# Hybrid trunk of mLSTM, convolution module and two gated feed-forward blocks

A Trainium2 kernel in Tile, and a series of changes to it. Each change is traced through the code, then its result is given.

The kernel keeps the residual stream of 512 tokens and 1024 channels in `xall`, as eight slices of 128 channels, and runs an mLSTM mixer, a feed-forward block, a convolution module and a second feed-forward block with the final norm. The projection weights come in by DMA through `wraw`, are split into a high and a low part in `wsp`, and each product with them is three matmuls accumulated in one PSUM bank. The vector, scalar and GpSimd engines do the norms, gates, depthwise taps and activations. The 31-tap convolution is shared out: channel blocks 0, 2 and 4 mainly on `V`, block 1 on `A` and `G`, and blocks 3, 5, 6 and 7 as Toeplitz matmuls. Order comes from dependencies tracked per tile, from slots that are given at a tile's first write, and from a few explicit `issue_after` edges.

## The inputs

The reference program's inputs, by name, type and shape:

~~~text
x: float32 [1, 512, 1024]
norm_mix: float32 [2, 1024]
norm_ffn: float32 [2, 1024]
norm_final: float32 [1024]
m_w_in: float32 [1, 1024, 3080]
m_conv_w: float32 [1, 4, 1024]
m_conv_b: float32 [1, 1024]
m_b_gates: float32 [1, 8]
m_head_norm: float32 [1, 1024]
m_w_out: float32 [1, 1024, 1024]
c_w_in: float32 [1, 1024, 2048]
c_b_in: float32 [1, 2048]
c_dw_w: float32 [1, 31, 1024]
c_dw_b: float32 [1, 1024]
c_ln_g: float32 [1, 1024]
c_ln_b: float32 [1, 1024]
c_w_out: float32 [1, 1024, 1024]
c_b_out: float32 [1, 1024]
f_w_up: float32 [2, 1024, 5632]
f_conv_w: float32 [2, 3, 5632]
f_conv_b: float32 [2, 5632]
f_w_down: float32 [2, 2816, 1024]
~~~

## The kernel

This version passes the check below.

~~~python
import numpy as np
from contextlib import ExitStack
import concourse.bass as bass
import concourse.tile as tile
from concourse import mybir
from concourse.masks import make_identity
from concourse._compat import with_exitstack
F32 = mybir.dt.float32
F32R = mybir.dt.float32r
AF = mybir.ActivationFunctionType
ALU = mybir.AluOpType
P = 128
T = 512
D = 1024
KD = D // P
FF = 2816
NF = FF // P
NH = 4
DV = 256
NTB = T // P
CK = 31
EPS = 1e-6
QSCALE = 128.0 ** -0.5
NEG = -1.0e30
NPH = 4
NTAU = T // NPH
NJ = (CK + 2 * NPH - 3) // NPH
GR = 68
_COLS = {}
_off = 0
for _n, _w in [("norm_mix", 16), ("norm_ffn", 16), ("norm_final", 8), ("mconv_w", 32),
               ("mconv_b", 8), ("head_norm", 8), ("c_b_in", 16), ("dw_w", 8 * CK),
               ("dw_b", 8), ("ln_g", 8), ("ln_b", 8), ("c_b_out", 8),
               ("fconv_w", 2 * 44 * 3), ("fconv_b", 88), ("b_gates", 1)]:
    _COLS[_n] = _off
    _off += _w
NPAR = _off
@with_exitstack
def hybrid_trunk(ctx, tc, x_in, par_in, tph_in, wg_in, wv_in, wqk_in, wo_in, mout_in, cin_in,
                 cout_in, up_in, down_in, out):
    nc = tc.nc
    V, A, G, PE = nc.vector, nc.scalar, nc.gpsimd, nc.tensor
    const = ctx.enter_context(tc.tile_pool(name="const", bufs=1))
    wraw = ctx.enter_context(tc.tile_pool(name="wraw", bufs=4))
    wsp = ctx.enter_context(tc.tile_pool(name="wsp", bufs=3))
    work = ctx.enter_context(tc.tile_pool(name="work", bufs=1))
    psum = ctx.enter_context(tc.tile_pool(name="psum", bufs=6, space=bass.MemoryType.PSUM))
    psms = ctx.enter_context(tc.tile_pool(name="psms", bufs=2, space=bass.MemoryType.PSUM))
    uid = [0]
    def nm(s):
        uid[0] += 1
        return f"{s}_{uid[0]}"
    def bank():
        return psum.tile([P, T], F32, tag="mm", name=nm("mm"))
    def small():
        return psms.tile([P, T], F32, tag="ms", name=nm("ms"))
    par = const.tile([P, NPAR], F32, name="par")
    nc.scalar.dma_start(out=par[:, :16], in_=par_in[:, :16])
    def pcol(name, i):
        o = _COLS[name] + i
        return par[:, o : o + 1]
    xall = const.tile([P, KD, T], F32, name="xall")
    xt = [xall[:, m, :] for m in range(KD)]
    ident = const.tile([P, P], F32, name="ident")
    make_identity(nc, ident)
    ones = const.tile([P, P], F32, name="ones")
    G.memset(ones, 1.0)
    invd = const.tile([P, P], F32, name="invd")
    G.memset(invd, 1.0 / D)
    onesr = const.tile([P, P], F32R, name="onesr")
    A.copy(onesr, ones)
    invdr = const.tile([P, P], F32R, name="invdr")
    A.copy(invdr, invd)
    mhalf = const.tile([P, 4], F32, name="mhalf")
    G.memset(mhalf, -0.5)
    seq = []
    for h in range(2):
        for u in range(4):
            seq.append((wv_in[h, u], 1024))
        if h == 0:
            seq.append((wg_in, KD * 36))
    for what in "q0 o0 o1 q1 o2 o3 q2 o4 q3 o5 o6 o7".split():
        i = int(what[1])
        if what[0] == "q":
            seq += [(wqk_in[i], 1024), (wqk_in[4 + i], 1024)]
        else:
            seq.append((wo_in[i], 1024))
    for m in range(8):
        seq.append((mout_in[m], 1024))
    def ffn_units(l):
        for j in range(NF):
            seq.append((up_in[l, j], 1024))
            seq.append((up_in[l, NF + j], 1024))
        for m in range(8):
            for k0, k1 in ((0, 8), (8, 16), (16, 22)):
                seq.append((down_in[l, m, :, k0 * P : k1 * P], (k1 - k0) * P))
    ffn_units(0)
    for j in range(8):
        seq += [(cin_in[j], 1024), (cin_in[8 + j], 1024)]
    for m in range(8):
        seq.append((cout_in[m], 1024))
    ffn_units(1)
    st = {"dma": 0, "split": 0, "get": 0}
    raws, splits = {}, {}
    def feed_to(ndma, nsplit):
        while st["dma"] < min(ndma, len(seq)):
            i = st["dma"]
            ap, n = seq[i]
            r = wraw.tile([P, 1024], F32, tag="wr", name=f"wr{i}")
            nc.sync.dma_start(out=r[:, :n], in_=ap)
            raws[i] = r
            st["dma"] += 1
        while st["split"] < min(nsplit, len(seq)):
            i = st["split"]
            n = seq[i][1]
            r = raws.pop(i)
            hi = wsp.tile([P, 1024], F32R, tag="wh", name=f"wh{i}")
            lo = wsp.tile([P, 1024], F32R, tag="wl", name=f"wl{i}")
            st["last"] = A.copy(hi[:, :n], r[:, :n])
            V.tensor_tensor(out=lo[:, :n], in0=r[:, :n], in1=hi[:, :n], op=ALU.subtract)
            splits[i] = (hi, lo)
            st["split"] += 1
    def next_unit():
        i = st["get"]
        feed_to(i + 4, i + 2)
        st["get"] += 1
        return splits.pop(i)
    def mm3(ps, lh, ll, rh, rl, start, stop):
        PE.matmul(ps, lh, rh, start=start, stop=False)
        PE.matmul(ps, lh, rl, start=False, stop=False)
        PE.matmul(ps, ll, rh, start=False, stop=stop)
    xh = [None] * KD
    xl = [None] * KD
    class Norm:
        acc = None
    def norm_split(m, g):
        x = xt[m]
        xh[m] = const.tile([P, T], F32R, tag=f"xh{m}", name=nm(f"xh{m}"))
        xl[m] = const.tile([P, T], F32R, tag=f"xl{m}", name=nm(f"xl{m}"))
        A.mul(xh[m], x, g)
        V.scalar_tensor_tensor(out=xl[m], in0=x, scalar=g, in1=xh[m].bitcast(F32),
                               op0=ALU.mult, op1=ALU.subtract)
    def norm_prep(nrm, m, g):
        norm_split(m, g)
        norm_sq(nrm, m, slice(0, T))
    def norm_sq(nrm, m, c):
        if m == 0 and c.start == 0:
            nrm.acc = work.tile([P, T], F32, tag="acc", name=nm("acc"))
        if m == 0:
            A.activation(nrm.acc[:, c], xt[m][:, c], AF.Square)
            return
        sq = work.tile([P, T], F32, tag="tmp", name=nm("sq"), bufs=4)
        A.activation(sq[:, c], xt[m][:, c], AF.Square)
        e = G if m < KD - 1 else V
        e.tensor_tensor(out=nrm.acc[:, c], in0=nrm.acc[:, c], in1=sq[:, c], op=ALU.add)
    def blocks(t, c):
        return t[:, c].rearrange("p (a b) -> p a b", b=P)
    def to_rows(src, c, tag):
        nb = (c.stop - c.start) // P
        dg = work.tile([P, T], F32, tag="tmp", name=nm("dg"), bufs=4)
        V.tensor_tensor(out=blocks(dg, c), in0=src,
                        in1=ident[:].unsqueeze(1).to_broadcast([P, nb, P]), op=ALU.mult)
        r4 = work.tile([P, NTB], F32, tag=tag, name=nm(tag))
        V.tensor_reduce(out=r4[:, :nb], in_=blocks(dg, c), op=ALU.add, axis=mybir.AxisListType.X)
        return r4
    def from_rows(r4, nb, pb):
        hl = work.tile([P, 2, NTB], F32R, tag="hl", name=nm("hl"))
        V.tensor_copy(hl[:, 0, :nb], r4[:, :nb])
        V.tensor_tensor(out=hl[:, 1, :nb], in0=r4[:, :nb], in1=hl[:, 0, :nb], op=ALU.subtract)
        for i in range(2):
            dg = work.tile([P, NTB, P], F32R, tag="tmp", name=nm("dgr"), bufs=4)
            v = V.tensor_tensor(out=dg[:, :nb], in0=ident[:].unsqueeze(1).to_broadcast([P, nb, P]),
                            in1=hl[:, i, :nb].bitcast(F32).unsqueeze(2).to_broadcast([P, nb, P]),
                            op=ALU.mult)
            PE.matmul(pb, onesr, dg[:, :nb].rearrange("p a b -> p (a b)"), start=i == 0, stop=i == 1)
        return v
    def col_mean(ps, t, c, w):
        h = work.tile([P, T], F32R, tag="tmp", name=nm("ch"), bufs=4)
        l = work.tile([P, T], F32R, tag="tmp", name=nm("cl"), bufs=4)
        A.copy(h[:, c], t[:, c])
        V.tensor_tensor(out=l[:, c], in0=t[:, c], in1=h[:, c], op=ALU.subtract)
        PE.matmul(ps, w, h[:, c], start=True, stop=False)
        PE.matmul(ps, w, l[:, c], start=False, stop=True)
    def rsqrt4(r4, nb, tag):
        o4 = work.tile([P, NTB], F32, tag=tag, name=nm(tag))
        G.tensor_tensor(out=o4[:, :nb], in0=r4[:, :nb], in1=mhalf[:, :nb], op=ALU.pow)
        return o4
    def row_sums(ps, t, c, w, start, stop):
        nb = (c.stop - c.start) // P
        for b in range(nb):
            s = slice(c.start + b * P, c.start + (b + 1) * P)
            PE.matmul(ps[:, 2 * b : 2 * b + 2], t[:, s], w[:, :2], start=start and b == 0,
                      stop=stop and b == nb - 1)
    def norm_rows(nrm, c):
        n = c.stop - c.start
        ps = small()
        col_mean(ps[:, :n], nrm.acc, c, invdr)
        r4 = to_rows(ps[:, :n].rearrange("p (a b) -> p a b", b=P), c, "ms4")
        V.tensor_scalar(out=r4[:, : n // P], in0=r4[:, : n // P], scalar1=EPS, scalar2=None,
                        op0=ALU.add)
        return rsqrt4(r4, n // P, "rs4")
    hooks = []
    def run_hook():
        if hooks:
            hooks.pop(0)()
    def norm_finish(nrm):
        def first():
            rs["mid"] = norm_rows(nrm, slice(0, T))
        def second():
            rs["r4"] = rs["mid"]
            pb = small()
            from_rows(rs["r4"], NTB, pb)
            rs["b"] = work.tile([P, T], F32, tag="rsb", name=nm("rsb"))
            A.copy(rs["b"], pb)
        hooks.extend([first, second])
    rs = {}
    nrm = Norm()
    first = wraw.tile([P, 1024], F32, tag="wr", name="wr0")
    for c in range(2):
        cs = slice(c * T, c * T + T)
        nc.sync.dma_start(out=first[:, cs], in_=seq[0][0][:, cs])
        nc.sync.dma_start(out=xt[c], in_=x_in[c])
    for m in range(2, KD):
        nc.sync.dma_start(out=xt[m], in_=x_in[m])
    hi = wsp.tile([P, 1024], F32R, tag="wh", name="wh0")
    lo = wsp.tile([P, 1024], F32R, tag="wl", name="wl0")
    for c in range(2):
        cs = slice(c * T, c * T + T)
        A.copy(hi[:, cs], first[:, cs])
        V.tensor_tensor(out=lo[:, cs], in0=first[:, cs], in1=hi[:, cs], op=ALU.subtract)
        norm_split(c, pcol("norm_mix", c))
    splits[0] = (hi, lo)
    st["dma"] = st["split"] = 1
    feed_to(2, 1)
    nc.scalar.dma_start(out=par[:, 16:], in_=par_in[:, 16:])
    for m in range(2, 4):
        norm_split(m, pcol("norm_mix", m))
    feed_to(4, 2)
    for m in range(4, KD):
        norm_split(m, pcol("norm_mix", m))
    feed_to(4, 3)
    with tc.issue_after(st["last"].ins):
        for m in range(KD):
            norm_sq(nrm, m, slice(0, T))
    norm_finish(nrm)
    mctx = ExitStack()
    mp = mctx.enter_context(tc.tile_pool(name="mlstm", bufs=1))
    fm = mp.tile([P, 5 * P], F32, name="fm")
    G.memset(fm, NEG)
    G.affine_select(out=fm[:, P : 2 * P], in_=fm[:, P : 2 * P], pattern=[[1, P]], base=0,
                    channel_multiplier=-1, compare_op=ALU.not_equal, fill=0.0)
    self_ = mp.tile([GR, 2 * NH, P], F32, tag="hn", name="self", bufs=2)
    G.memset(self_, 0.0)
    for b, base in ((0, -64), (NH, -32 + NH)):
        G.affine_select(out=self_[:, b : b + NH, :], in_=self_[:, b : b + NH, :],
                        pattern=[[1, NH], [0, P]], base=64 if b == 0 else 32,
                        channel_multiplier=-1, compare_op=ALU.not_equal, fill=1.0)
    sel = mp.tile([GR, 2 * NH, P], F32R, name="sel")
    A.copy(sel, self_)
    st4 = mp.tile([GR, T], F32, name="st4")
    G.memset(st4, 0.0)
    VW = DV + 2
    vh = [mp.tile([P, NTB, VW], F32R, tag=f"vgh{h}", name=f"vh{h}") for h in range(NH)]
    vl = [mp.tile([P, NTB, VW], F32R, tag=f"vgl{h}", name=f"vl{h}") for h in range(NH)]
    for h in range(NH):
        V.memset(vh[h][:, :, DV:VW].bitcast(F32), 1.0)
        V.memset(vl[h][:, :, DV:VW].bitcast(F32), 0.0)
    def v_pair(hp):
        pv = [bank() for _ in range(NTB)]
        for u in range(4):
            wh, wl = next_unit()
            for kk in range(2):
                k = 2 * u + kk
                c = slice(kk * T, (kk + 1) * T)
                for tb in range(NTB):
                    s = slice(tb * P, (tb + 1) * P)
                    mm3(pv[tb], xh[k][:, s], xl[k][:, s], wh[:, c], wl[:, c], k == 0, k == KD - 1)
                if k >= 6:
                    run_hook()
        return pv
    def v_store(hp, pv):
        for tb in range(NTB):
            for i in range(2):
                h = 2 * hp + i
                o = vh[h][:, tb, :DV]
                src = pv[tb][:, i * DV : (i + 1) * DV]
                A.mul(o, src, rs["r4"][:, tb : tb + 1])
                V.scalar_tensor_tensor(out=vl[h][:, tb, :DV], in0=src,
                                       scalar=rs["r4"][:, tb : tb + 1], in1=o.bitcast(F32),
                                       op0=ALU.mult, op1=ALU.subtract)
    pv = v_pair(0)
    wgh, wgl = next_unit()
    pg = small()
    for k in range(KD):
        c = slice(k * 36, (k + 1) * 36)
        mm3(pg[:36, :], wgh[:, c], wgl[:, c], xh[k], xl[k], k == 0, k == KD - 1)
    v_store(0, pv)
    V.tensor_tensor(out=pg[:36, :], in0=pg[:36, :], in1=rs["b"][:36, :], op=ALU.mult)
    A.activation(st4[:36, :], pg[:36, :], AF.Identity,
                 bias=par[:36, _COLS["b_gates"] : _COLS["b_gates"] + 1])
    gt = [mp.tile([36, T], F32, tag="se", name=f"gt{i}", bufs=4)[32:36, :] for i in range(4)]
    zf, (ga, gu, gl, gr) = st4[32:36, :], gt
    V.scalar_tensor_tensor(out=ga, in0=zf, scalar=-1.0, in1=zf, op0=ALU.mult, op1=ALU.max)
    A.activation(ga, ga, AF.Exp, scale=-1.0)
    V.tensor_scalar(out=gu, in0=ga, scalar1=1.0, scalar2=None, op0=ALU.add)
    A.activation(gl, gu, AF.Ln)
    A.activation(gr, gl, AF.Exp, scale=-1.0)
    V.scalar_tensor_tensor(out=gu, in0=gu, scalar=-1.0, in1=ga, op0=ALU.add, op1=ALU.subtract)
    V.tensor_tensor(out=gu, in0=gu, in1=gr, op=ALU.mult)
    V.tensor_tensor(out=gl, in0=gl, in1=gu, op=ALU.subtract)
    lfr = mp.tile([4, T], F32, tag="cv", name="lfr", bufs=2)
    V.scalar_tensor_tensor(out=lfr, in0=zf, scalar=0.0, in1=gl, op0=ALU.min, op1=ALU.subtract)
    A.copy(st4[64:68, :], lfr)
    V.tensor_tensor_scan(st4[32:36, :], lfr, st4[0:4, :], 0.0, ALU.add, ALU.max)
    sth = mp.tile([GR, T], F32R, name="sth")
    stl = mp.tile([GR, T], F32R, name="stl")
    A.copy(sth, st4)
    V.tensor_tensor(out=stl, in0=st4, in1=sth, op=ALU.subtract)
    v_store(1, v_pair(1))
    pt = small()
    for tb in range(NTB):
        PE.transpose(pt[:, tb * GR : (tb + 1) * GR], st4[:, tb * P : (tb + 1) * P], ident[:GR, :GR])
    ptv = pt[:, : NTB * GR].rearrange("p (a b) -> p a b", a=NTB)
    li4 = mp.tile([P, NTB, NH], F32, name="li4")
    emn = mp.tile([P, NTB, NH], F32, name="emn")
    V.tensor_copy(li4, ptv[:, :, 0:4])
    A.activation(emn, ptv[:, :, 32:36], AF.Exp, scale=-1.0)
    def conv_taps(u, t, w, k):
        for s in range(1, k):
            V.scalar_tensor_tensor(out=t[:, s:], in0=u[:, : T - s], scalar=w(k - 1 - s),
                                   in1=t[:, s:], op0=ALU.mult, op1=ALU.add)
    def proj(units, ps):
        wh, wl = units
        for k in range(KD):
            c = slice(k * P, (k + 1) * P)
            mm3(ps, wh[:, c], wl[:, c], xh[k], xl[k], k == 0, k == KD - 1)
            if k == 5:
                run_hook()
    def qk_block(m):
        ps = bank()
        proj(next_unit(), ps)
        V.tensor_tensor(out=ps, in0=ps, in1=rs["b"], op=ALU.mult)
        t = mp.tile([P, T], F32, tag="cv", name=nm("cv"), bufs=2)
        A.activation(t, ps, AF.Identity, scale=pcol("mconv_w", m * 4 + 3), bias=pcol("mconv_b", m))
        conv_taps(ps, t, lambda i: pcol("mconv_w", m * 4 + i), 4)
        A.activation(t, t, AF.Silu)
        a = mp.tile([P, T], F32R, tag="qkh", name=nm("qkh"), bufs=4)
        b = mp.tile([P, T], F32R, tag="qkl", name=nm("qkl"), bufs=4)
        A.copy(a, t)
        V.tensor_tensor(out=b, in0=t, in1=a, op=ALU.subtract)
        return a, b
    sig = [None] * 8
    def o_block(m):
        ps = bank()
        proj(next_unit(), ps)
        V.tensor_tensor(out=ps, in0=ps, in1=rs["b"], op=ALU.mult)
        sig[m] = mp.tile([P, T], F32, tag="sig", name=nm("sig"), bufs=4)
        A.activation(sig[m], ps, AF.Sigmoid)
    T0 = [0, 128, 256, 256]
    def att_decay(h):
        plf, pm = small(), small()
        for p, i in ((plf, h), (pm, NH + h)):
            PE.matmul(p, sel[:, i, :], sth, start=True, stop=False)
            PE.matmul(p, sel[:, i, :], stl, start=False, stop=True)
        es = []
        for i in range(NTB):
            t0 = T0[i]
            w = T - t0
            o = P + t0 - i * P
            e = mp.tile([P, T], F32, tag="se", name=nm("se"), bufs=4)
            V.tensor_tensor_scan(e[:, :w], plf[:, t0:], fm[:, o : o + w], NEG, ALU.add, ALU.max)
            es.append((i, t0, w, e))
        for i, t0, w, e in es:
            V.scalar_tensor_tensor(out=e[:, :w], in0=e[:, :w], scalar=li4[:, i, h : h + 1],
                                   in1=pm[:, t0:], op0=ALU.add, op1=ALU.subtract)
            A.activation(e[:, :w], e[:, :w], AF.Exp)
        return es
    def att_scores(es, q, k):
        qh, ql = q
        kh, kl = k
        res = []
        for i, t0, w, e in es:
            ps = bank()
            s = slice(i * P, (i + 1) * P)
            mm3(ps[:, :w], kh[:, s], kl[:, s], qh[:, t0:], ql[:, t0:], True, True)
            V.scalar_tensor_tensor(out=e[:, :w], in0=ps[:, :w], scalar=QSCALE, in1=e[:, :w],
                                   op0=ALU.mult, op1=ALU.mult)
            a = mp.tile([P, w], F32R, tag=f"sh{i}", name=nm("sh"))
            b = mp.tile([P, w], F32R, tag=f"sl{i}", name=nm("sl"))
            A.copy(a[:, :w], e[:, :w])
            V.tensor_tensor(out=b[:, :w], in0=e[:, :w], in1=a[:, :w], op=ALU.subtract)
            res.append((a, b, t0))
        return res
    gh, gl_ = [], []
    def att_out(h, S):
        hn = mp.tile([P, NTB, DV], F32, tag="hn", name=nm("hn"), bufs=2)
        sc = mp.tile([P, 3, NTB], F32, tag="sc", name=nm("sc"), bufs=2)
        ssq, dn, rr = sc[:, 0], sc[:, 1], sc[:, 2]
        pvs = []
        for j in range(NTB):
            pv = bank()
            for i in range(j + 1):
                a, b, t0 = S[i]
                s = slice(j * P - t0, (j + 1) * P - t0)
                mm3(pv[:, :VW], a[:, s], b[:, s], vh[h][:, i, :], vl[h][:, i, :], i == 0, i == j)
            den, d1 = pv[:, DV : DV + 1], dn[:, j : j + 1]
            V.scalar_tensor_tensor(out=d1, in0=den, scalar=-1.0, in1=emn[:, j, h : h + 1],
                                   op0=ALU.mult, op1=ALU.max)
            V.tensor_tensor(out=d1, in0=den, in1=d1, op=ALU.max)
            scr = mp.tile([P, DV], F32, tag="scr", name=nm("scr"))
            A.activation(scr, pv[:, :DV], AF.Square, scale=DV ** -0.5,
                         accum_out=ssq[:, j : j + 1])
            pvs.append(pv)
        V.tensor_tensor(out=dn, in0=dn, in1=dn, op=ALU.mult)
        V.scalar_tensor_tensor(out=rr, in0=dn, scalar=EPS, in1=ssq, op0=ALU.mult, op1=ALU.add)
        rn = rsqrt4(rr, NTB, "rn")
        for j in range(NTB):
            A.mul(hn[:, j, :], pvs[j][:, :DV], rn[:, j : j + 1])
        return h, hn
    def att_close(h, hn):
        th = mp.tile([P, 2, T], F32R, tag=f"vgh{h}", name=f"gh{h}")
        tl = mp.tile([P, 2, T], F32R, tag=f"vgl{h}", name=f"gl{h}")
        for c in range(2):
            ch = 2 * h + c
            gh.append(th[:, c, :])
            gl_.append(tl[:, c, :])
            pt = bank()
            for j in range(NTB):
                PE.transpose(pt[:, j * P : (j + 1) * P], hn[:, j, c * P : (c + 1) * P], ident)
            V.scalar_tensor_tensor(out=pt, in0=pt, scalar=pcol("head_norm", ch), in1=sig[ch],
                                   op0=ALU.mult, op1=ALU.mult)
            A.copy(gh[ch], pt)
            V.tensor_tensor(out=gl_[ch], in0=pt, in1=gh[ch], op=ALU.subtract)
    def qk(h):
        return qk_block(h), qk_block(4 + h)
    E = att_decay(0)
    q = qk(0)
    o_block(0)
    o_block(1)
    S = att_scores(E, *q)
    E = att_decay(1)
    q = qk(1)
    H0 = att_out(0, S)
    o_block(2)
    o_block(3)
    S = att_scores(E, *q)
    att_close(*H0)
    E = att_decay(2)
    q = qk(2)
    H1 = att_out(1, S)
    o_block(4)
    S = att_scores(E, *q)
    att_close(*H1)
    E = att_decay(3)
    q = qk(3)
    H2 = att_out(2, S)
    o_block(5)
    S = att_scores(E, *q)
    att_close(*H2)
    o_block(6)
    H3 = att_out(3, S)
    o_block(7)
    att_close(*H3)
    def out_proj(srch, srcl, bias, g):
        nrm = Norm()
        w2 = next_unit(), next_unit()
        p2 = bank(), bank()
        for k in range(KD):
            c = slice(k * P, (k + 1) * P)
            for (wh, wl), ps in zip(w2, p2):
                mm3(ps, wh[:, c], wl[:, c], srch[k], srcl[k], k == 0, k == KD - 1)
        for m in range(8):
            if m < 2:
                ps = p2[m]
            else:
                ps = bank()
                wh, wl = next_unit()
                for k in range(KD):
                    c = slice(k * P, (k + 1) * P)
                    mm3(ps, wh[:, c], wl[:, c], srch[k], srcl[k], k == 0, k == KD - 1)
            if bias is None:
                V.tensor_tensor(out=xt[m], in0=ps, in1=xt[m], op=ALU.add)
            else:
                V.scalar_tensor_tensor(out=xt[m], in0=ps, scalar=pcol(bias, m), in1=xt[m],
                                       op0=ALU.add, op1=ALU.add)
            norm_prep(nrm, m, pcol(*g(m)))
        norm_finish(nrm)
    out_proj(gh, gl_, None, lambda m: ("norm_ffn", m))
    mctx.close()
    def ffn(l, g=None, last=False):
        fctx = ExitStack()
        fp = fctx.enter_context(tc.tile_pool(name=nm("ffn"), bufs=1))
        yh = fp.tile([P, NF, T], F32R, name=nm("yh"))
        yl = fp.tile([P, NF, T], F32R, name=nm("yl"))
        for j in range(NF):
            pa, pb = bank(), bank()
            proj(next_unit(), pa)
            proj(next_unit(), pb)
            ta = fp.tile([P, T], F32, tag="ta", name=nm("ta"), bufs=2)
            tb = fp.tile([P, T], F32, tag="tb", name=nm("tb"), bufs=2)
            both = ((pa, ta, l * 44 + j), (pb, tb, l * 44 + NF + j))
            for ps, t, m in both:
                V.tensor_tensor(out=ps, in0=ps, in1=rs["b"], op=ALU.mult)
                A.activation(t, ps, AF.Identity, scale=pcol("fconv_w", m * 3 + 2),
                             bias=pcol("fconv_b", m))
            for s in (1, 2):
                for ps, t, m in both:
                    V.scalar_tensor_tensor(out=t[:, s:], in0=ps[:, : T - s],
                                           scalar=pcol("fconv_w", m * 3 + 2 - s),
                                           in1=t[:, s:], op0=ALU.mult, op1=ALU.add)
            A.activation(ta, ta, AF.Silu)
            V.tensor_tensor(out=ta, in0=ta, in1=tb, op=ALU.mult)
            A.copy(yh[:, j, :], ta)
            V.tensor_tensor(out=yl[:, j, :], in0=ta, in1=yh[:, j, :], op=ALU.subtract)
        nrm = Norm()
        for m in range(8):
            ps = bank()
            if last and m == KD - 1:
                units = [next_unit() for _ in range(3)]
                for i in range(5, KD - 1):
                    A.mul(xt[i], xt[i], pcol("norm_final", i))
                def finish(p2, c2):
                    V.tensor_tensor(out=xt[m][:, c2], in0=p2[:, :256], in1=xt[m][:, c2], op=ALU.add)
                    sq = work.tile([P, T], F32, tag="tmp", name=nm("sq"), bufs=4)
                    A.activation(sq[:, c2], xt[m][:, c2], AF.Square)
                    A.mul(xt[m][:, c2], xt[m][:, c2], pcol("norm_final", m))
                    yield
                    pr = small()
                    row_sums(pr, nrm.acc, c2, invd, True, False)
                    row_sums(pr, sq, c2, invd, False, True)
                    r4 = work.tile([P, NTB], F32, tag="ms4", name=nm("ms4"))
                    V.tensor_scalar(out=r4[:, :2], in0=pr[:, 0:4:2], scalar1=EPS, scalar2=None,
                                    op0=ALU.add)
                    r4 = rsqrt4(r4, 2, "rs4")
                    yield
                    pb = small()
                    from_rows(r4, 2, pb[:, :256])
                    rb = work.tile([P, 256], F32, tag="rsb", name=nm("rsb"))
                    A.copy(rb, pb[:, :256])
                    yield
                    for i in (0, 5, 1, 6, 2, 7, 3, 4):
                        if i >= 5:
                            G.tensor_tensor(out=xt[i][:, c2], in0=xt[i][:, c2], in1=rb, op=ALU.mult)
                        else:
                            V.scalar_tensor_tensor(out=xt[i][:, c2], in0=xt[i][:, c2],
                                                   scalar=pcol("norm_final", i), in1=pb[:, :256],
                                                   op0=ALU.mult, op1=ALU.mult)
                    for i0, i1, q in ((0, 2, nc.sync), (2, 4, nc.scalar), (4, 6, nc.sync), (6, 8, nc.scalar)):
                        q.dma_start(out=out[i0:i1].rearrange("m p t -> p m t")[:, :, c2],
                                    in_=xall[:, i0:i1, c2])
                pend = iter(())
                for hf in range(2):
                    c2 = slice(hf * 256, hf * 256 + 256)
                    p2 = ps if hf == 0 else bank()
                    for k in range(NF):
                        wh, wl = units[k // 8]
                        c = slice((k % 8) * P, (k % 8 + 1) * P)
                        mm3(p2[:, :256], wh[:, c], wl[:, c], yh[:, k, c2], yl[:, k, c2],
                            k == 0, k == NF - 1)
                        if k in (3, 13):
                            next(pend, None)
                    prev, pend = pend, finish(p2, c2)
                    next(pend)
                    for _ in prev:
                        pass
                for _ in pend:
                    pass
                break
            for k0, k1 in ((0, 8), (8, 16), (16, 22)):
                wh, wl = next_unit()
                for k in range(k0, k1):
                    c = slice((k - k0) * P, (k - k0 + 1) * P)
                    mm3(ps, wh[:, c], wl[:, c], yh[:, k, :], yl[:, k, :], k == 0, k == NF - 1)
            V.tensor_tensor(out=xt[m], in0=ps, in1=xt[m], op=ALU.add)
            if last:
                norm_sq(nrm, m, slice(0, T))
            else:
                norm_prep(nrm, m, pcol(*g(m)))
        if not last:
            norm_finish(nrm)
        fctx.close()
    ffn(0, lambda m: ("norm_mix", 8 + m))
    cctx = ExitStack()
    cp = cctx.enter_context(tc.tile_pool(name="conv", bufs=1))
    DVE_CH, POOL_CH, PE_CH = (0, 2, 4), (1,), (3, 5, 6, 7)
    NV, NG, NG4, NPRE = 5, 4, 9, 1
    cacc2 = cp.tile([P, T], F32, name="caccp")
    p128 = cp.tile([P, P], F32, name="p128")
    G.memset(p128, 1.0 / P)
    pdvr = cp.tile([P, P], F32R, name="pdvr")
    A.copy(pdvr, p128)
    cacc = {c: cp.tile([P, T], F32, name=f"cacc{c}") for c in range(8)}
    tph = cp.tile([P, 8 * 4 * NJ * NPH], F32, name="tph")
    nc.sync.dma_start(out=tph, in_=tph_in)
    msk4 = cp.tile([P, P // NPH, 1], F32, name="msk4")
    V.tensor_reduce(out=msk4[:, :, 0], in_=ident.rearrange("p (a b) -> p a b", b=NPH), op=ALU.add,
                    axis=mybir.AxisListType.X)
    def glu(j, perm):
        pa, pb = bank(), bank()
        proj(next_unit(), pa)
        background(NV, NG)
        proj(next_unit(), pb)
        sg = cp.tile([P, T], F32, tag="sg", name=nm("sg"), bufs=2)
        V.tensor_tensor(out=pb, in0=pb, in1=rs["b"], op=ALU.mult)
        V.tensor_tensor(out=pa, in0=pa, in1=rs["b"], op=ALU.mult)
        A.activation(sg, pb, AF.Sigmoid, bias=pcol("c_b_in", 8 + j))
        u = cp.tile([P, T], F32, tag="u", name=nm("u"), bufs=4)
        if perm:
            V.scalar_tensor_tensor(
                out=u.rearrange("p (q t) -> p t q", q=NPH),
                in0=pa.rearrange("p (t q) -> p t q", q=NPH), scalar=pcol("c_b_in", j),
                in1=sg.rearrange("p (t q) -> p t q", q=NPH), op0=ALU.add, op1=ALU.mult)
        else:
            V.scalar_tensor_tensor(out=u, in0=pa, scalar=pcol("c_b_in", j), in1=sg, op0=ALU.add,
                                   op1=ALU.mult)
        return u
    def dw(j, i):
        return pcol("dw_w", j * CK + i)
    def conv_start(j, u):
        A.activation(cacc[j], u, AF.Identity, scale=dw(j, CK - 1), bias=pcol("dw_b", j))
    def pool_tap(j, u, s):
        p = cp.tile([P, T], F32, tag="cprod", name=nm("cprod"), bufs=2)
        A.mul(p[:, s:], u[:, : T - s], dw(j, CK - 1 - s))
        a = cacc2 if j == 4 else cacc[j]
        G.tensor_tensor(out=a[:, s:], in0=a[:, s:], in1=p[:, s:], op=ALU.add)
    def dve_tap(j, u, s):
        V.scalar_tensor_tensor(out=cacc[j][:, s:], in0=u[:, : T - s],
                               scalar=dw(j, CK - 1 - s), in1=cacc[j][:, s:],
                               op0=ALU.mult, op1=ALU.add)
    def toeplitz(j):
        n = 4 * NJ
        toe = cp.tile([P, 4, NJ, P], F32, tag="toe", name=nm("toe"), bufs=2)
        o = j * n * NPH
        a = tph[:, o : o + n * NPH].rearrange("p (n q) -> p n q", q=NPH)
        b = P // NPH
        for g in range(4):
            G.tensor_tensor(
                out=toe[:, g].rearrange("p n (c q) -> p n c q", q=NPH),
                in0=msk4[:].unsqueeze(1).to_broadcast([P, NJ, b, NPH]),
                in1=a[:, g * NJ : (g + 1) * NJ].unsqueeze(2).to_broadcast([P, NJ, b, NPH]),
                op=ALU.mult)
        return toe
    def shuffle(u):
        us = cp.tile([P, 4, NJ - 1 + NTAU], F32, tag="us", name=nm("us"), bufs=2)
        G.memset(us[:, :, : NJ - 1], 0.0)
        up = u.rearrange("p (q t) -> p q t", q=NPH)
        for g in range(4):
            nc.scalar.dma_start(out=us[:, g, NJ - 1 :], in_=up[32 * g : 32 * g + 32])
        return us
    def conv_pe(j, us, toe):
        back = cacc[j].rearrange("p (q t) -> p q t", q=NPH)
        for hf in range(2):
            ps = bank()
            for g in range(2):
                for i in range(NJ):
                    PE.matmul(ps[:, g * NTAU : (g + 1) * NTAU], toe[:, 2 * hf + g, i, :],
                              us[:, 2 * hf + g, NJ - 1 - i : NJ - 1 - i + NTAU],
                              start=i == 0, stop=i == NJ - 1)
            co = cp.tile([P, 2, NTAU], F32, tag="co", name=nm("co"), bufs=4)
            A.copy(co.rearrange("p g t -> p (g t)"), ps[:, : 2 * NTAU])
            for g in range(2):
                o = 32 * (2 * hf + g)
                (nc.scalar if g == 0 else nc.sync).dma_start(out=back[o : o + 32], in_=co[:, g])
    vtaps, gtaps = [], []
    def background(nv, ng):
        for q, n, f in ((vtaps, nv, dve_tap), (gtaps, ng, pool_tap)):
            for _ in range(min(n, len(q))):
                f(*q.pop(0))
    kb = cp.tile([P, T], F32, name="kb")
    s1 = cp.tile([P, T], F32, name="s1")
    s2 = cp.tile([P, T], F32, name="s2")
    d = {}
    FIRST, LAST = PE_CH[0], PE_CH[-1]
    def shift():
        d[FIRST] = cp.tile([P, T], F32, name=f"d{FIRST}")
        A.activation(d[FIRST].rearrange("p (t q) -> p t q", q=NPH),
                     cacc[FIRST].rearrange("p (q t) -> p t q", q=NPH), AF.Identity,
                     bias=pcol("dw_b", FIRST))
        pk = small()
        col_mean(pk, d[FIRST], slice(0, T), pdvr)
        A.copy(kb, pk)
        V.tensor_tensor(out=d[FIRST], in0=d[FIRST], in1=kb, op=ALU.subtract)
        G.tensor_copy(s1, d[FIRST])
        A.activation(s2, d[FIRST], AF.Square)
    def stats(j, e):
        if j in PE_CH:
            d[j] = cp.tile([P, T], F32, name=f"d{j}")
            V.scalar_tensor_tensor(
                out=d[j].rearrange("p (t q) -> p t q", q=NPH),
                in0=cacc[j].rearrange("p (q t) -> p t q", q=NPH), scalar=pcol("dw_b", j),
                in1=kb.rearrange("p (t q) -> p t q", q=NPH), op0=ALU.add, op1=ALU.subtract)
        else:
            d[j] = cacc[j]
            (e or V).tensor_tensor(out=d[j], in0=cacc[j], in1=kb, op=ALU.subtract)
        sq = cp.tile([P, T], F32, tag="csq", name=nm("csq"), bufs=2)
        A.activation(sq, d[j], AF.Square)
        if e is not None:
            e.tensor_tensor(out=s1, in0=s1, in1=d[j], op=ALU.add)
            e.tensor_tensor(out=s2, in0=s2, in1=sq, op=ALU.add)
        return sq
    PLAN = {
        5: [lambda: conv_pe(3, *us[3])],
        6: [shift],
        13: [lambda: stats(1, G)],
        14: [lambda: stats(0, V), lambda: stats(5, V)],
        15: [lambda: stats(2, V), lambda: stats(6, V)],
    }
    us = {}
    for j in range(8):
        u = glu(j, j in PE_CH)
        if j in PE_CH:
            us[j] = shuffle(u), toeplitz(j)
        else:
            conv_start(j, u)
            if j == 4:
                A.mul(cacc2[:, 1:], u[:, : T - 1], dw(j, CK - 2))
                G.memset(cacc2[:, 0:1], 0.0)
                for s in range(2, CK):
                    (gtaps if s < 2 + NG4 else vtaps).append((j, u, s))
            else:
                (vtaps if j in DVE_CH else gtaps).extend((j, u, s) for s in range(1, CK))
        background(NV, NG)
        for f in PLAN.get(j, ()):
            f()
    for j in PE_CH[1:]:
        background(2 * NV, 2 * NG)
        conv_pe(j, *us[j])
        for f in PLAN.get(j + 8, ()):
            f()
    background(999, 999)
    G.tensor_tensor(out=cacc[4], in0=cacc[4], in1=cacc2, op=ALU.add)
    sq4 = stats(4, None)
    sq7 = stats(LAST, None)
    pr1, pr2, pmu = small(), small(), bank()
    for i, (t1, t2) in enumerate(((s1, s2), (d[4], sq4), (d[LAST], sq7))):
        row_sums(pr1, t1, slice(0, T), invd, i == 0, i == 2)
        row_sums(pr2, t2, slice(0, T), invd, i == 0, i == 2)
    vm = work.tile([P, 3, NTB], F32, tag="vm", name="vm")
    V.tensor_copy(vm[:, 0], pr1[:, 0:8:2])
    V.tensor_tensor(out=vm[:, 1], in0=vm[:, 0], in1=vm[:, 0], op=ALU.mult)
    V.tensor_tensor(out=vm[:, 1], in0=pr2[:, 0:8:2], in1=vm[:, 1], op=ALU.subtract)
    v1 = V.tensor_scalar(out=vm[:, 1], in0=vm[:, 1], scalar1=0.0, scalar2=EPS, op0=ALU.max,
                         op1=ALU.add)
    from_rows(vm[:, 0], NTB, pmu)
    lr4 = rsqrt4(vm[:, 1], NTB, "rs4")
    plr = small()
    v2 = from_rows(lr4, NTB, plr)
    lrb, mub = plr, pmu
    zht = cp.tile([P, KD, T], F32R, tag="toe", name="zht", bufs=2)
    zlt = cp.tile([P, KD, T], F32R, tag="toe", name="zlt", bufs=2)
    zh = [zht[:, c, :] for c in range(KD)]
    zl = [zlt[:, c, :] for c in range(KD)]
    after = v1
    for j in range(8):
        with tc.issue_after(after.ins):
            after = V.tensor_tensor(out=d[j], in0=d[j], in1=mub, op=ALU.subtract)
        with tc.issue_after((v2 if j < NPRE else after).ins):
            after = V.tensor_tensor(out=d[j], in0=d[j], in1=lrb, op=ALU.mult)
        A.activation(d[j], d[j], AF.Silu, scale=pcol("ln_g", j), bias=pcol("ln_b", j))
        A.copy(zh[j], d[j])
        V.tensor_tensor(out=zl[j], in0=d[j], in1=zh[j], op=ALU.subtract)
    out_proj(zh, zl, "c_b_out", lambda m: ("norm_ffn", 8 + m))
    cctx.close()
    ffn(1, last=True)
def _layout(inputs):
    f = {k: np.asarray(v) for k, v in inputs.items()}
    def ch(a):
        a = a.reshape(a.shape[:-1] + (-1, P))
        return np.moveaxis(a, -1, 0).reshape(P, -1)
    def taps(w):
        k, c = w.shape
        return w.reshape(k, c // P, P).transpose(2, 1, 0).reshape(P, -1)
    def cols(w, n=P):
        k, c = w.shape
        return w.reshape(k // P, P, c // n, n).transpose(2, 1, 0, 3).reshape(c // n, P, -1)
    bg = np.zeros((P, 1), np.float32)
    bg[0:4, 0], bg[32:36, 0] = f["m_b_gates"][0][:4], f["m_b_gates"][0][4:]
    dw = f["c_dw_w"][0].reshape(CK, KD, 4, P // 4)
    dph = np.zeros((P // NPH, NPH, KD, 4, NJ, NPH), np.float32)
    for p in range(NPH):
        for j in range(NJ):
            for q in range(NPH):
                lag = NPH * j + q - p
                if 0 <= lag < CK:
                    dph[:, p, :, :, j, q] = dw[CK - 1 - lag].transpose(2, 0, 1)
    par = np.concatenate([
        ch(f["norm_mix"]), ch(f["norm_ffn"]), ch(f["norm_final"]),
        taps(f["m_conv_w"][0]), ch(f["m_conv_b"][0]), ch(f["m_head_norm"][0]),
        ch(f["c_b_in"][0]), taps(f["c_dw_w"][0]), ch(f["c_dw_b"][0]),
        ch(f["c_ln_g"][0]), ch(f["c_ln_b"][0]), ch(f["c_b_out"][0]),
        taps(f["f_conv_w"][0]), taps(f["f_conv_w"][1]), ch(f["f_conv_b"]),
        bg,
    ], axis=1)
    w = f["m_w_in"][0]
    wv = w[:, D : 2 * D].reshape(4, 2, P, 2, T).transpose(3, 0, 2, 1, 4).reshape(2, 4, P, -1)
    wg = np.zeros((P, KD, 36), np.float32)
    wg[:, :, 0:4] = w[:, 3 * D : 3 * D + 4].reshape(KD, P, 4).transpose(1, 0, 2)
    wg[:, :, 32:36] = w[:, 3 * D + 4 :].reshape(KD, P, 4).transpose(1, 0, 2)
    wg = wg.reshape(P, -1)
    arrs = [
        f["x"][0].T.reshape(KD, P, T), par, dph.reshape(P, -1), wg, wv, cols(w[:, :D]), cols(w[:, 2 * D : 3 * D]),
        cols(f["m_w_out"][0]), cols(f["c_w_in"][0]), cols(f["c_w_out"][0]),
        np.stack([cols(f["f_w_up"][l]) for l in range(2)]),
        np.stack([cols(f["f_w_down"][l]) for l in range(2)]),
    ]
    return [np.ascontiguousarray(a) for a in arrs]
_OUTS = [((KD, P, T), "float32")]
def kernel(**inputs):
    import concourse.bacc as _bacc
    import concourse.tile as _tile
    from concourse import mybir as _mybir
    from concourse.bass_utils import run_bass_kernel_spmd as _run
    nc = _bacc.Bacc("TRN2", target_bir_lowering=False, num_devices=1)
    arrays, args = {}, []
    for i, a in enumerate(_layout(inputs)):
        arrays[f"in_{i}_dram"] = a
        args.append(nc.dram_tensor(f"in_{i}_dram", a.shape, _mybir.dt.from_np(a.dtype), kind="ExternalInput").ap())
    for i, (shape, dtype) in enumerate(_OUTS):
        dt = _mybir.dt.from_np(np.dtype(dtype))
        args.append(nc.dram_tensor(f"out_{i}_dram", shape, dt, kind="ExternalOutput").ap())
    with _tile.TileContext(nc, schedule_with_timeline_sim=True) as tc:
        hybrid_trunk(tc, *args)
    r = _run(nc, [arrays], core_ids=[0])
    o = r.results[0]["out_0_dram"]
    return np.ascontiguousarray(o.reshape(D, T).T).reshape(1, T, D)
~~~

## The check

Each version is built for the chip and then run in the instruction-level simulator with its race detector on. The run must end, and the outputs must be finite and agree with the reference within bounds. A version can fail by a data race (a PSUM bank conflict among them), a semaphore race, a deadlock, NaN or inf, wrong values, a read of memory that it has not written, or a refusal by the build. The simulator fills memory that was never written with NaN and refuses most reads of bytes that still belong to an earlier tile. Tile gives a tile its slot at its first write; tiles of one tag take their slots in the order in which the code first writes them, while other ready work may be reordered; a deadlock over slots is found when the kernel is built.

## Change 1, to the kernel above

~~~diff
--- before.py
+++ after.py
@@ -185,12 +185,13 @@
         o4 = work.tile([P, NTB], F32, tag=tag, name=nm(tag))
         G.tensor_tensor(out=o4[:, :nb], in0=r4[:, :nb], in1=mhalf[:, :nb], op=ALU.pow)
         return o4
-    def row_sums(ps, t, c, w, start, stop):
+    def row_sums(ps, ts, c, w):
         nb = (c.stop - c.start) // P
-        for b in range(nb):
-            s = slice(c.start + b * P, c.start + (b + 1) * P)
-            PE.matmul(ps[:, 2 * b : 2 * b + 2], t[:, s], w[:, :2], start=start and b == 0,
-                      stop=stop and b == nb - 1)
+        for i, t in enumerate(ts):
+            for b in range(nb):
+                s = slice(c.start + b * P, c.start + (b + 1) * P)
+                PE.matmul(ps[:, 2 * b : 2 * b + 2], t[:, s], w[:, :2], start=i + b == 0,
+                          stop=i == len(ts) - 1 and b == nb - 1)
     def norm_rows(nrm, c):
         n = c.stop - c.start
         ps = small()
@@ -526,8 +527,7 @@
                     A.mul(xt[m][:, c2], xt[m][:, c2], pcol("norm_final", m))
                     yield
                     pr = small()
-                    row_sums(pr, nrm.acc, c2, invd, True, False)
-                    row_sums(pr, sq, c2, invd, False, True)
+                    row_sums(pr, (nrm.acc, sq), c2, invd)
                     r4 = work.tile([P, NTB], F32, tag="ms4", name=nm("ms4"))
                     V.tensor_scalar(out=r4[:, :2], in0=pr[:, 0:4:2], scalar1=EPS, scalar2=None,
                                     op0=ALU.add)
@@ -537,7 +537,6 @@
                     from_rows(r4, 2, pb[:, :256])
                     rb = work.tile([P, 256], F32, tag="rsb", name=nm("rsb"))
                     A.copy(rb, pb[:, :256])
-                    yield
                     for i in (0, 5, 1, 6, 2, 7, 3, 4):
                         if i >= 5:
                             G.tensor_tensor(out=xt[i][:, c2], in0=xt[i][:, c2], in1=rb, op=ALU.mult)
@@ -545,7 +544,7 @@
                             V.scalar_tensor_tensor(out=xt[i][:, c2], in0=xt[i][:, c2],
                                                    scalar=pcol("norm_final", i), in1=pb[:, :256],
                                                    op0=ALU.mult, op1=ALU.mult)
-                    for i0, i1, q in ((0, 2, nc.sync), (2, 4, nc.scalar), (4, 6, nc.sync), (6, 8, nc.scalar)):
+                    for i0, i1, q in ((0, 3, nc.sync), (3, 6, nc.scalar), (6, 8, nc.sync)):
                         q.dma_start(out=out[i0:i1].rearrange("m p t -> p m t")[:, :, c2],
                                     in_=xall[:, i0:i1, c2])
                 pend = iter(())
@@ -557,12 +556,12 @@
                         c = slice((k % 8) * P, (k % 8 + 1) * P)
                         mm3(p2[:, :256], wh[:, c], wl[:, c], yh[:, k, c2], yl[:, k, c2],
                             k == 0, k == NF - 1)
-                        if k in (3, 13):
+                        if k in (3, 17):
                             next(pend, None)
-                    prev, pend = pend, finish(p2, c2)
+                    for _ in pend:
+                        pass
+                    pend = finish(p2, c2)
                     next(pend)
-                    for _ in prev:
-                        pass
                 for _ in pend:
                     pass
                 break
@@ -702,8 +701,8 @@
         5: [lambda: conv_pe(3, *us[3])],
         6: [shift],
         13: [lambda: stats(1, G)],
-        14: [lambda: stats(0, V), lambda: stats(5, V)],
-        15: [lambda: stats(2, V), lambda: stats(6, V)],
+        14: [lambda: stats(0, G), lambda: stats(5, G)],
+        15: [lambda: stats(2, G), lambda: stats(6, V)],
     }
     us = {}
     for j in range(8):
@@ -732,9 +731,8 @@
     sq4 = stats(4, None)
     sq7 = stats(LAST, None)
     pr1, pr2, pmu = small(), small(), bank()
-    for i, (t1, t2) in enumerate(((s1, s2), (d[4], sq4), (d[LAST], sq7))):
-        row_sums(pr1, t1, slice(0, T), invd, i == 0, i == 2)
-        row_sums(pr2, t2, slice(0, T), invd, i == 0, i == 2)
+    row_sums(pr1, (s1, d[4], d[LAST]), slice(0, T), invd)
+    row_sums(pr2, (s2, sq4, sq7), slice(0, T), invd)
     vm = work.tile([P, 3, NTB], F32, tag="vm", name="vm")
     V.tensor_copy(vm[:, 0], pr1[:, 0:8:2])
     V.tensor_tensor(out=vm[:, 1], in0=vm[:, 0], in1=vm[:, 0], op=ALU.mult)
~~~

The change makes `row_sums` take a tuple of tensors, drains the `finish` generators at other points with one `yield` fewer, uses three output stores per half, and moves three `stats` calls to `G`. Two things are to be checked: whether the start flag in `row_sums` lets every column pair accumulate all of `ts`, and whether each `finish` generator is resumed through its stores.

`start=i + b == 0` is true for the first matmul of a call only, and every call has a PSUM tile of its own. The Trainium skill's page "PSUM — Partial Sum Buffer" says that such a matmul clears the written bits of its whole bank on the quadrants it writes, here all four, and that a later matmul overwrites where the bit is clear and adds where it is set. So for i of 0 the other pairs overwrite, and for each later i every pair adds: all of `ts` is counted.

`finish` has two `yield`s. After half 0 `next(pend)` runs part one; in half 1, k of 3 runs `row_sums` and `rsqrt4`, and k of 17 runs `from_rows`, the scaling and the stores. Half 1's generator is started by `next(pend)` and finished by the last `for _ in pend:`. The three stores cover all eight channels.

The `stats` calls keep their places in program order, so the tracked dependencies on `s1` and `s2` hold.

Verdict: it passes the check.

Result: the version passed the check.

## Change 2, on top of change 1

~~~diff
--- before.py
+++ after.py
@@ -537,6 +537,7 @@
                     from_rows(r4, 2, pb[:, :256])
                     rb = work.tile([P, 256], F32, tag="rsb", name=nm("rsb"))
                     A.copy(rb, pb[:, :256])
+                    yield
                     for i in (0, 5, 1, 6, 2, 7, 3, 4):
                         if i >= 5:
                             G.tensor_tensor(out=xt[i][:, c2], in0=xt[i][:, c2], in1=rb, op=ALU.mult)
@@ -544,7 +545,7 @@
                             V.scalar_tensor_tensor(out=xt[i][:, c2], in0=xt[i][:, c2],
                                                    scalar=pcol("norm_final", i), in1=pb[:, :256],
                                                    op0=ALU.mult, op1=ALU.mult)
-                    for i0, i1, q in ((0, 3, nc.sync), (3, 6, nc.scalar), (6, 8, nc.sync)):
+                    for i0, i1, q in ((0, 2, nc.sync), (2, 4, nc.scalar), (4, 6, nc.sync), (6, 8, nc.scalar)):
                         q.dma_start(out=out[i0:i1].rearrange("m p t -> p m t")[:, :, c2],
                                     in_=xall[:, i0:i1, c2])
                 pend = iter(())
@@ -582,8 +583,7 @@
     cctx = ExitStack()
     cp = cctx.enter_context(tc.tile_pool(name="conv", bufs=1))
     DVE_CH, POOL_CH, PE_CH = (0, 2, 4), (1,), (3, 5, 6, 7)
-    NV, NG, NG4, NPRE = 5, 4, 9, 1
-    cacc2 = cp.tile([P, T], F32, name="caccp")
+    NV, NG = 5, 4
     p128 = cp.tile([P, P], F32, name="p128")
     G.memset(p128, 1.0 / P)
     pdvr = cp.tile([P, P], F32R, name="pdvr")
@@ -620,8 +620,7 @@
     def pool_tap(j, u, s):
         p = cp.tile([P, T], F32, tag="cprod", name=nm("cprod"), bufs=2)
         A.mul(p[:, s:], u[:, : T - s], dw(j, CK - 1 - s))
-        a = cacc2 if j == 4 else cacc[j]
-        G.tensor_tensor(out=a[:, s:], in0=a[:, s:], in1=p[:, s:], op=ALU.add)
+        G.tensor_tensor(out=cacc[j][:, s:], in0=cacc[j][:, s:], in1=p[:, s:], op=ALU.add)
     def dve_tap(j, u, s):
         V.scalar_tensor_tensor(out=cacc[j][:, s:], in0=u[:, : T - s],
                                scalar=dw(j, CK - 1 - s), in1=cacc[j][:, s:],
@@ -690,10 +689,10 @@
                 in1=kb.rearrange("p (t q) -> p t q", q=NPH), op0=ALU.add, op1=ALU.subtract)
         else:
             d[j] = cacc[j]
-            (e or V).tensor_tensor(out=d[j], in0=cacc[j], in1=kb, op=ALU.subtract)
+            e.tensor_tensor(out=d[j], in0=cacc[j], in1=kb, op=ALU.subtract)
         sq = cp.tile([P, T], F32, tag="csq", name=nm("csq"), bufs=2)
         A.activation(sq, d[j], AF.Square)
-        if e is not None:
+        if j != LAST:
             e.tensor_tensor(out=s1, in0=s1, in1=d[j], op=ALU.add)
             e.tensor_tensor(out=s2, in0=s2, in1=sq, op=ALU.add)
         return sq
@@ -711,13 +710,7 @@
             us[j] = shuffle(u), toeplitz(j)
         else:
             conv_start(j, u)
-            if j == 4:
-                A.mul(cacc2[:, 1:], u[:, : T - 1], dw(j, CK - 2))
-                G.memset(cacc2[:, 0:1], 0.0)
-                for s in range(2, CK):
-                    (gtaps if s < 2 + NG4 else vtaps).append((j, u, s))
-            else:
-                (vtaps if j in DVE_CH else gtaps).extend((j, u, s) for s in range(1, CK))
+            (vtaps if j in DVE_CH else gtaps).extend((j, u, s) for s in range(1, CK))
         background(NV, NG)
         for f in PLAN.get(j, ()):
             f()
@@ -727,12 +720,11 @@
         for f in PLAN.get(j + 8, ()):
             f()
     background(999, 999)
-    G.tensor_tensor(out=cacc[4], in0=cacc[4], in1=cacc2, op=ALU.add)
-    sq4 = stats(4, None)
-    sq7 = stats(LAST, None)
+    stats(4, V)
+    sq = stats(LAST, V)
     pr1, pr2, pmu = small(), small(), bank()
-    row_sums(pr1, (s1, d[4], d[LAST]), slice(0, T), invd)
-    row_sums(pr2, (s2, sq4, sq7), slice(0, T), invd)
+    row_sums(pr1, (s1, d[LAST]), slice(0, T), invd)
+    row_sums(pr2, (s2, sq), slice(0, T), invd)
     vm = work.tile([P, 3, NTB], F32, tag="vm", name="vm")
     V.tensor_copy(vm[:, 0], pr1[:, 0:8:2])
     V.tensor_tensor(out=vm[:, 1], in0=vm[:, 0], in1=vm[:, 0], op=ALU.mult)
@@ -744,16 +736,16 @@
     plr = small()
     v2 = from_rows(lr4, NTB, plr)
     lrb, mub = plr, pmu
+    for after, js in ((v1, (0,)), (v2, (1, 2, 3, 4, 5, 6, 7))):
+        with tc.issue_after(after.ins):
+            for j in js:
+                V.tensor_tensor(out=d[j], in0=d[j], in1=mub, op=ALU.subtract)
     zht = cp.tile([P, KD, T], F32R, tag="toe", name="zht", bufs=2)
     zlt = cp.tile([P, KD, T], F32R, tag="toe", name="zlt", bufs=2)
     zh = [zht[:, c, :] for c in range(KD)]
     zl = [zlt[:, c, :] for c in range(KD)]
-    after = v1
     for j in range(8):
-        with tc.issue_after(after.ins):
-            after = V.tensor_tensor(out=d[j], in0=d[j], in1=mub, op=ALU.subtract)
-        with tc.issue_after((v2 if j < NPRE else after).ins):
-            after = V.tensor_tensor(out=d[j], in0=d[j], in1=lrb, op=ALU.mult)
+        V.tensor_tensor(out=d[j], in0=d[j], in1=lrb, op=ALU.mult)
         A.activation(d[j], d[j], AF.Silu, scale=pcol("ln_g", j), bias=pcol("ln_b", j))
         A.copy(zh[j], d[j])
         V.tensor_tensor(out=zl[j], in0=d[j], in1=zh[j], op=ALU.subtract)
~~~

The change removes `cacc2`, gives all taps of channel 4 to `dve_tap`, folds channel 4 into `s1` and `s2`, regroups the mean subtractions, and splits the output stores in four with a `yield` before the scaling. Two things are to be checked: whether `pr1` and `pr2` count each channel exactly once, and whether `cacc[4]` holds all its taps before `stats(4, V)` reads it.

`shift` sets `s1` and `s2` from channel 3. The plan calls `stats` for channels 1, 0, 5, 2 and 6, and `stats(4, V)` follows. All six satisfy `j != LAST` and add `d[j]` and `sq`, so the sums hold seven channels. `stats(LAST, V)` fails that test, so it leaves the sums alone and returns `sq`; channel 7 enters through `(s1, d[LAST])` and `(s2, sq)`. Each of the eight channels is counted once, against `invd` of 1/1024.

`conv_start` gives `cacc[4]` its bias and s of 0, and `vtaps` gets s of 1 to 30, since 4 is in `DVE_CH`. For channels 0, 2 and 4 that makes 90 taps. The main loop pops 5 at j of 0 and 10 at each later j, 75 in all; the second loop pops 10 and then the last 5. The queue is empty before `stats(4, V)`, and the in-place writes to `cacc[4]` order that read.

The regrouped subtractions follow `v1` or `v2` and precede the products with `lrb`; the drain `for _ in pend:` passes the extra `yield`.

Verdict: it passes the check.

Result: the version passed the check.

## Change 3, on top of change 2

~~~diff
--- before.py
+++ after.py
@@ -537,7 +537,6 @@
                     from_rows(r4, 2, pb[:, :256])
                     rb = work.tile([P, 256], F32, tag="rsb", name=nm("rsb"))
                     A.copy(rb, pb[:, :256])
-                    yield
                     for i in (0, 5, 1, 6, 2, 7, 3, 4):
                         if i >= 5:
                             G.tensor_tensor(out=xt[i][:, c2], in0=xt[i][:, c2], in1=rb, op=ALU.mult)
@@ -545,7 +544,7 @@
                             V.scalar_tensor_tensor(out=xt[i][:, c2], in0=xt[i][:, c2],
                                                    scalar=pcol("norm_final", i), in1=pb[:, :256],
                                                    op0=ALU.mult, op1=ALU.mult)
-                    for i0, i1, q in ((0, 2, nc.sync), (2, 4, nc.scalar), (4, 6, nc.sync), (6, 8, nc.scalar)):
+                    for i0, i1, q in ((0, 3, nc.sync), (3, 6, nc.scalar), (6, 8, nc.sync)):
                         q.dma_start(out=out[i0:i1].rearrange("m p t -> p m t")[:, :, c2],
                                     in_=xall[:, i0:i1, c2])
                 pend = iter(())
@@ -583,7 +582,8 @@
     cctx = ExitStack()
     cp = cctx.enter_context(tc.tile_pool(name="conv", bufs=1))
     DVE_CH, POOL_CH, PE_CH = (0, 2, 4), (1,), (3, 5, 6, 7)
-    NV, NG = 5, 4
+    NV, NG, NG4, NPRE = 5, 4, 9, 1
+    cacc2 = cp.tile([P, T], F32, name="caccp")
     p128 = cp.tile([P, P], F32, name="p128")
     G.memset(p128, 1.0 / P)
     pdvr = cp.tile([P, P], F32R, name="pdvr")
@@ -620,7 +620,8 @@
     def pool_tap(j, u, s):
         p = cp.tile([P, T], F32, tag="cprod", name=nm("cprod"), bufs=2)
         A.mul(p[:, s:], u[:, : T - s], dw(j, CK - 1 - s))
-        G.tensor_tensor(out=cacc[j][:, s:], in0=cacc[j][:, s:], in1=p[:, s:], op=ALU.add)
+        a = cacc2 if j == 4 else cacc[j]
+        G.tensor_tensor(out=a[:, s:], in0=a[:, s:], in1=p[:, s:], op=ALU.add)
     def dve_tap(j, u, s):
         V.scalar_tensor_tensor(out=cacc[j][:, s:], in0=u[:, : T - s],
                                scalar=dw(j, CK - 1 - s), in1=cacc[j][:, s:],
@@ -736,16 +737,16 @@
     plr = small()
     v2 = from_rows(lr4, NTB, plr)
     lrb, mub = plr, pmu
-    for after, js in ((v1, (0,)), (v2, (1, 2, 3, 4, 5, 6, 7))):
-        with tc.issue_after(after.ins):
-            for j in js:
-                V.tensor_tensor(out=d[j], in0=d[j], in1=mub, op=ALU.subtract)
     zht = cp.tile([P, KD, T], F32R, tag="toe", name="zht", bufs=2)
     zlt = cp.tile([P, KD, T], F32R, tag="toe", name="zlt", bufs=2)
     zh = [zht[:, c, :] for c in range(KD)]
     zl = [zlt[:, c, :] for c in range(KD)]
+    after = v1
     for j in range(8):
-        V.tensor_tensor(out=d[j], in0=d[j], in1=lrb, op=ALU.mult)
+        with tc.issue_after(after.ins):
+            after = V.tensor_tensor(out=d[j], in0=d[j], in1=mub, op=ALU.subtract)
+        with tc.issue_after((v2 if j < NPRE else after).ins):
+            after = V.tensor_tensor(out=d[j], in0=d[j], in1=lrb, op=ALU.mult)
         A.activation(d[j], d[j], AF.Silu, scale=pcol("ln_g", j), bias=pcol("ln_b", j))
         A.copy(zh[j], d[j])
         V.tensor_tensor(out=zl[j], in0=d[j], in1=zh[j], op=ALU.subtract)
~~~

The change drops a `yield` in `finish`, uses three output stores per half, declares `cacc2` again with a branch for it in `pool_tap`, and interleaves the mean subtractions and `lrb` products under `issue_after`. Two things are to be checked: whether every tap of channel 4 ends up in `cacc[4]` with no read of an unwritten `cacc2`, and whether the `issue_after` edges from `v1`, `v2` and `after` form no cycle.

The tile declared in `cacc2` appears only in `pool_tap`, and there only for j of 4. `gtaps` receives the taps of channel 1 alone, since 0, 2 and 4 are in `DVE_CH` and go to `vtaps`. So the branch is never taken: the tile takes no slot and nothing reads it. Channel 4's taps s of 1 to 30 run through `dve_tap` into `cacc[4]`, after `conv_start` gave it s of 0, and `background(999, 999)` leaves both queues empty before `stats(4, V)`.

`tc.issue_after(after.ins)` evaluates `after` before the block rebinds it. For j of 0 the subtraction follows `v1` and the product follows `v2`; for j of 1 to 7 the subtraction follows the previous product, and the product follows its own subtraction. `v1` and `v2` are traced before the loop, so each of the 16 edges ties a `V` instruction to an earlier one, and no cycle exists.

`finish` has two `yield`s: k of 3 and 17 run half 0 to its end, and the last drain completes half 1.

Verdict: it passes the check.

Result: the version passed the check.

## Change 4, on top of change 2

~~~diff
--- before.py
+++ after.py
@@ -537,7 +537,6 @@
                     from_rows(r4, 2, pb[:, :256])
                     rb = work.tile([P, 256], F32, tag="rsb", name=nm("rsb"))
                     A.copy(rb, pb[:, :256])
-                    yield
                     for i in (0, 5, 1, 6, 2, 7, 3, 4):
                         if i >= 5:
                             G.tensor_tensor(out=xt[i][:, c2], in0=xt[i][:, c2], in1=rb, op=ALU.mult)
@@ -545,7 +544,7 @@
                             V.scalar_tensor_tensor(out=xt[i][:, c2], in0=xt[i][:, c2],
                                                    scalar=pcol("norm_final", i), in1=pb[:, :256],
                                                    op0=ALU.mult, op1=ALU.mult)
-                    for i0, i1, q in ((0, 2, nc.sync), (2, 4, nc.scalar), (4, 6, nc.sync), (6, 8, nc.scalar)):
+                    for i0, i1, q in ((0, 3, nc.sync), (3, 6, nc.scalar), (6, 8, nc.sync)):
                         q.dma_start(out=out[i0:i1].rearrange("m p t -> p m t")[:, :, c2],
                                     in_=xall[:, i0:i1, c2])
                 pend = iter(())
@@ -557,12 +556,12 @@
                         c = slice((k % 8) * P, (k % 8 + 1) * P)
                         mm3(p2[:, :256], wh[:, c], wl[:, c], yh[:, k, c2], yl[:, k, c2],
                             k == 0, k == NF - 1)
-                        if k in (3, 17):
+                        if k in (3, 13):
                             next(pend, None)
-                    for _ in pend:
+                    prev, pend = pend, finish(p2, c2)
+                    next(pend)
+                    for _ in prev:
                         pass
-                    pend = finish(p2, c2)
-                    next(pend)
                 for _ in pend:
                     pass
                 break
~~~

The change drops the `yield` before the scaling in `finish`, uses three output stores per half, resumes the pending generator at k of 3 and 13, and starts the new generator before draining `prev`. Two things are to be checked: whether both generators run through their scaling and stores exactly once, and whether the `tmp` and `rsb` slots are free whenever the next half writes them.

`finish` has two `yield`s, so three parts. In half 0 `pend` is `iter(())` and nothing is resumed; after the loop `prev` is that empty iterator, and `next(pend)` runs part one of half 0. In half 1, k of 3 runs `row_sums` and `rsqrt4`, and k of 13 runs `from_rows`, the scaling and the three stores, to the end. Then `prev` is spent, `next(pend)` runs part one of half 1, and the final `for _ in pend:` runs its parts two and three. `p2` and `c2` are arguments, so each generator keeps its own half.

Tag `tmp` has four slots. Half 0's `sq` is read by `row_sums` at k of 3, and its two `dgr` tiles by the matmuls of `from_rows` at k of 13. All three have their last reader before half 1 writes its `sq`. Tag `rsb` has one slot: half 0's `rb` is last read by the `G` products of channels 5 to 7, which are traced before half 1's `A.copy(rb, pb[:, :256])` and wait for nothing of half 1.

Verdict: it passes the check.

Result: the version passed the check.

## Change 5, on top of change 2

~~~diff
--- before.py
+++ after.py
@@ -537,7 +537,6 @@
                     from_rows(r4, 2, pb[:, :256])
                     rb = work.tile([P, 256], F32, tag="rsb", name=nm("rsb"))
                     A.copy(rb, pb[:, :256])
-                    yield
                     for i in (0, 5, 1, 6, 2, 7, 3, 4):
                         if i >= 5:
                             G.tensor_tensor(out=xt[i][:, c2], in0=xt[i][:, c2], in1=rb, op=ALU.mult)
@@ -545,7 +544,7 @@
                             V.scalar_tensor_tensor(out=xt[i][:, c2], in0=xt[i][:, c2],
                                                    scalar=pcol("norm_final", i), in1=pb[:, :256],
                                                    op0=ALU.mult, op1=ALU.mult)
-                    for i0, i1, q in ((0, 2, nc.sync), (2, 4, nc.scalar), (4, 6, nc.sync), (6, 8, nc.scalar)):
+                    for i0, i1, q in ((0, 3, nc.sync), (3, 6, nc.scalar), (6, 8, nc.sync)):
                         q.dma_start(out=out[i0:i1].rearrange("m p t -> p m t")[:, :, c2],
                                     in_=xall[:, i0:i1, c2])
                 pend = iter(())
@@ -689,10 +688,10 @@
                 in1=kb.rearrange("p (t q) -> p t q", q=NPH), op0=ALU.add, op1=ALU.subtract)
         else:
             d[j] = cacc[j]
-            e.tensor_tensor(out=d[j], in0=cacc[j], in1=kb, op=ALU.subtract)
+            (e or V).tensor_tensor(out=d[j], in0=cacc[j], in1=kb, op=ALU.subtract)
         sq = cp.tile([P, T], F32, tag="csq", name=nm("csq"), bufs=2)
         A.activation(sq, d[j], AF.Square)
-        if j != LAST:
+        if e is not None:
             e.tensor_tensor(out=s1, in0=s1, in1=d[j], op=ALU.add)
             e.tensor_tensor(out=s2, in0=s2, in1=sq, op=ALU.add)
         return sq
~~~

The change drops a `yield` in `finish`, uses three output stores per half, and makes `stats` update `s1` and `s2` whenever `e` is not None instead of whenever `j` differs from `LAST`. Two things are to be checked: whether the first half's scaling and stores complete when the generator is resumed at k of 17, and whether each channel enters the sums in `pr1` and `pr2` exactly once.

`finish` has two `yield`s. `next(pend)` after half 0 runs part one; in half 1, k of 3 reaches the second `yield`, and k of 17 runs `from_rows`, the scaling and the stores to the end. The last `for _ in pend:` completes half 1. The three stores cover all eight channels, so this place holds.

`shift` puts channel 3 into `s1` and `s2`, and `stats` adds 1, 0, 5, 2, 6 and 4 once each. Then `sq = stats(LAST, V)` passes `V` for `e`, so `if e is not None:` is true and channel 7 is added too: the sums hold all eight. `row_sums(pr1, (s1, d[LAST]), slice(0, T), invd)` adds `d[7]` again, and `row_sums(pr2, (s2, sq), slice(0, T), invd)` adds its squares again.

`invd` is 1/1024, but 9 × 128 = 1152 values are summed. With channels of equal size the mean square is 9/8 of the true one and the factor in `lrb` some 6 percent low, far above rounding. `mub` and `lrb` go into every `d[j]`, so the output has finite but wrong values.

Verdict: it gives wrong values.

Result: the version gave wrong values.

~~~text
output 0 (1, 512, 1024): relative error 3.072e-02 (under 2e-2 is asked for); farthest at (0, 2, 241): 9.909638404846191 for 8.191856384277344
~~~

## Change 6, on top of change 1

~~~diff
--- before.py
+++ after.py
@@ -537,6 +537,7 @@
                     from_rows(r4, 2, pb[:, :256])
                     rb = work.tile([P, 256], F32, tag="rsb", name=nm("rsb"))
                     A.copy(rb, pb[:, :256])
+                    yield
                     for i in (0, 5, 1, 6, 2, 7, 3, 4):
                         if i >= 5:
                             G.tensor_tensor(out=xt[i][:, c2], in0=xt[i][:, c2], in1=rb, op=ALU.mult)
@@ -544,7 +545,7 @@
                             V.scalar_tensor_tensor(out=xt[i][:, c2], in0=xt[i][:, c2],
                                                    scalar=pcol("norm_final", i), in1=pb[:, :256],
                                                    op0=ALU.mult, op1=ALU.mult)
-                    for i0, i1, q in ((0, 3, nc.sync), (3, 6, nc.scalar), (6, 8, nc.sync)):
+                    for i0, i1, q in ((0, 2, nc.sync), (2, 4, nc.scalar), (4, 6, nc.sync), (6, 8, nc.scalar)):
                         q.dma_start(out=out[i0:i1].rearrange("m p t -> p m t")[:, :, c2],
                                     in_=xall[:, i0:i1, c2])
                 pend = iter(())
@@ -556,12 +557,12 @@
                         c = slice((k % 8) * P, (k % 8 + 1) * P)
                         mm3(p2[:, :256], wh[:, c], wl[:, c], yh[:, k, c2], yl[:, k, c2],
                             k == 0, k == NF - 1)
-                        if k in (3, 17):
+                        if k in (3, 13):
                             next(pend, None)
-                    for _ in pend:
+                    prev, pend = pend, finish(p2, c2)
+                    next(pend)
+                    for _ in prev:
                         pass
-                    pend = finish(p2, c2)
-                    next(pend)
                 for _ in pend:
                     pass
                 break
@@ -701,8 +702,8 @@
         5: [lambda: conv_pe(3, *us[3])],
         6: [shift],
         13: [lambda: stats(1, G)],
-        14: [lambda: stats(0, G), lambda: stats(5, G)],
-        15: [lambda: stats(2, G), lambda: stats(6, V)],
+        14: [lambda: stats(0, V), lambda: stats(5, V)],
+        15: [lambda: stats(2, V), lambda: stats(6, V)],
     }
     us = {}
     for j in range(8):
~~~

The change restores the third `yield` in `finish`, the four output stores per half, the overlapped draining through `prev`, and the `V` engine for three `stats` calls, keeping the tuple form of `row_sums`. Two things are to be checked: whether both `finish` generators run to their stores with their tiles intact, and whether the updates of `s1` and `s2` by `G` and `V` are all complete before `row_sums` reads them.

`finish` now has three `yield`s. Part one of half 0 runs after its loop; in half 1, k of 3 runs `row_sums` and `rsqrt4`, and k of 13 runs `from_rows` and `A.copy(rb, pb[:, :256])`. Then `next(pend)` runs part one of half 1, which takes one `tmp` slot of four and touches only columns 256 to 511 of `xt[7]`, and `for _ in prev:` runs half 0's scaling and stores. Half 1's `small()` and `rsb` tiles are taken later, in the final drain, so `pb` and `rb` are intact. Four stores of two channels cover all eight.

`shift` writes `s1` on `G` and `s2` on `A`. `stats(1, G)` updates them on `G`, then `stats` of 0, 5, 2 and 6 on `V`. Each update reads and rewrites the whole tile, so the tracked dependencies make one chain across the engines, with semaphores generated from it. `stats(4, None)` and `stats(LAST, None)` leave the sums alone. `row_sums` reads the end of that chain, and the six channels in `s1` plus `d[4]` and `d[LAST]` make eight.

Verdict: it passes the check.

Result: the version passed the check.
